# A change to a kernel

A Trainium2 kernel in raw Bass. Each change is traced through the code before it is run; then its result is given, and at the end why.

## The inputs

From the reference program:

~~~python
D_MODEL = 1024
BATCH = 1
SEQ = 256
DEPTH = 1
DEC_BATCH = 8
DEC_SEQ = 8
PAST_LEN = 2048
PAGE_SIZE = 128
MIX_WIDTH = D_MODEL
ATTN_WIDTH = MIX_WIDTH // 2
CONV_CH = MIX_WIDTH - ATTN_WIDTH
N_HEADS = 8
HEAD_DIM = ATTN_WIDTH // N_HEADS
MOBA_BLOCK = 256
MOBA_TOPK = 3
Q_CHUNK = 32
CONV_K = 31
GN_GROUPS = 8
D_FF = ((8 * D_MODEL // 3 + 255) // 256) * 256
DEEPNORM_ALPHA = (2.0 * DEPTH) ** 0.25
DEEPNORM_BETA = (8.0 * DEPTH) ** -0.25
LN_EPS = 1e-5
NEG_INF = -1e30
kernel_name = 'hymba_moba_conformer_macaron_decoder_step'
_drawn_inputs = setup_inputs
def setup_inputs(seed: int = 0) -> dict:
    key = jax.random.key(seed)
    ks = jax.random.split(key, 32)
    n_pages = PAST_LEN // PAGE_SIZE
    n_pool = (DEC_BATCH * n_pages * 5) // 4
    f32 = jnp.float32
    def nrm(k, shape, s):
        return jax.random.normal(k, shape, f32) * s
    w_in = nrm(ks[8], (DEPTH, D_MODEL, 3 * ATTN_WIDTH + 2 * CONV_CH), D_MODEL ** -0.5)
    w_in = w_in.at[:, :, 2 * ATTN_WIDTH:3 * ATTN_WIDTH].multiply(DEEPNORM_BETA)
    page_table = jax.random.permutation(ks[5], n_pool)[:DEC_BATCH * n_pages].reshape(DEC_BATCH, n_pages).astype(jnp.int32)
    return {
        'x_prompt': nrm(ks[0], (BATCH, SEQ, D_MODEL), 1.0),
        'x_sample': nrm(ks[1], (DEC_BATCH, DEC_SEQ, D_MODEL), 1.0),
        'cache_k': nrm(ks[2], (DEPTH, n_pool, N_HEADS, PAGE_SIZE, HEAD_DIM), 1.0),
        'cache_v': nrm(ks[3], (DEPTH, n_pool, N_HEADS, PAGE_SIZE, HEAD_DIM), 1.0),
        'state_conv': nrm(ks[4], (DEPTH, DEC_BATCH, CONV_K - 1, CONV_CH), 1.0),
        'page_table': page_table,
        'c_prompt': nrm(ks[6], (BATCH, D_MODEL), 1.0),
        'c_sample': nrm(ks[7], (DEC_BATCH, D_MODEL), 1.0),
        'w_ada': nrm(ks[9], (DEPTH, D_MODEL, 9 * D_MODEL), D_MODEL ** -0.5),
        'b_ada': nrm(ks[10], (DEPTH, 9 * D_MODEL), 0.02),
        'ffn1_wg': nrm(ks[11], (DEPTH, D_MODEL, D_FF), D_MODEL ** -0.5),
        'ffn1_wu': nrm(ks[12], (DEPTH, D_MODEL, D_FF), D_MODEL ** -0.5),
        'ffn1_wd': nrm(ks[13], (DEPTH, D_FF, D_MODEL), D_FF ** -0.5 * DEEPNORM_BETA),
        'w_in': w_in,
        'w_dw': nrm(ks[14], (DEPTH, CONV_K, CONV_CH), CONV_K ** -0.5),
        'b_dw': nrm(ks[15], (DEPTH, CONV_CH), 0.02),
        'gn_g': 1.0 + nrm(ks[16], (DEPTH, CONV_CH), 0.05),
        'gn_b': nrm(ks[17], (DEPTH, CONV_CH), 0.02),
        'beta_attn': 1.0 + nrm(ks[18], (DEPTH, ATTN_WIDTH), 0.05),
        'beta_conv': 1.0 + nrm(ks[19], (DEPTH, CONV_CH), 0.05),
        'w_out': nrm(ks[20], (DEPTH, MIX_WIDTH, D_MODEL), MIX_WIDTH ** -0.5 * DEEPNORM_BETA),
        'ffn2_wg': nrm(ks[21], (DEPTH, D_MODEL, D_FF), D_MODEL ** -0.5),
        'ffn2_wu': nrm(ks[22], (DEPTH, D_MODEL, D_FF), D_MODEL ** -0.5),
        'ffn2_wd': nrm(ks[23], (DEPTH, D_FF, D_MODEL), D_FF ** -0.5 * DEEPNORM_BETA),
        'ln_g': 1.0 + nrm(ks[24], (DEPTH, 3, D_MODEL), 0.05),
        'ln_b': nrm(ks[25], (DEPTH, 3, D_MODEL), 0.02),
    }
def setup_inputs(seed=0):
    import zlib
    import numpy as np
    out = dict(_drawn_inputs(seed))
    spreads = {}
    factors = {'b_dw': 8.0, 'gn_g': 7.606, 'gn_b': 22.089, 'beta_attn': 64.0, 'beta_conv': 8.0}
    for name, (base, spread) in spreads.items():
        noise = np.random.default_rng([zlib.crc32(name.encode()), seed]).standard_normal(out[name].shape)
        drawn = base * np.exp(spread * noise) if base else spread * noise
        out[name] = __import__('jax').numpy.asarray(drawn.astype(out[name].dtype))
    for name, factor in factors.items():
        out[name] = (out[name] * factor).astype(out[name].dtype)
    return out
~~~

## The kernel

This version passes the check below. Parts that the changes do not touch are left out, as marked.

~~~python
from contextlib import ExitStack
import numpy as np
import concourse.bass as bass
from concourse import mybir
F32 = mybir.dt.float32
F32R = mybir.dt.float32r
I32 = mybir.dt.int32
U32 = mybir.dt.uint32
ALU = mybir.AluOpType
ACT = mybir.ActivationFunctionType
AX = mybir.AxisListType.X
P = 128
D = 1024
NCH = D // P
SEQ = 256
DB, DT = 8, 8
NS = DB * DT
T = SEQ + NS
NH, HD = 8, 64
AW = NH * HD
NHP = AW // P
CC = 512
NCC = CC // P
TAPS = 31
ST = TAPS - 1
PAST, PAGE, BLK = 2048, 128, 256
NPG = PAST // PAGE
NBLK = PAST // BLK
NPOOL = 160
# ... lines 30 to 34 left out
UC = 256
RING = 4
UMAX = NCH * UC
CB = ST + SEQ + DB * (ST + DT)
SB = ST + DT
QPITCH = P + DT
QB = 64 + P + DT + NHP * 2 * QPITCH
C_ID, C_LN, C_GN, C_REL, C_SEL = 0, P, 2 * P, 3 * P, 6 * P
# ... lines 43 to 58 left out
    for at, q0, keys in ((0, 0, P), (P, P, 2 * P)):
# ... lines 60 to 77 left out
ADA, UP1, DN1, WIN, WOUT, UP2, DN2 = (0, 0, 14), (14, 14, 44), (58, 58, 12), (70, 70, 10), (80, 144, 4), (84, 148, 22), (106, 170, 12)
KV0, KVN = 80, 64
ADAN = 9 * D // UC
# ... lines 81 to 84 left out
    before = KV0 // RING
# ... lines 86 to 94 left out
def build(nc, i, o):
    es = ExitStack()
    with es:
        def sb(name, shape, dt=F32, stack=es):
            return stack.enter_context(nc.sbuf_tensor(name, shape, dt))
        def sem(name):
            return es.enter_context(nc.semaphore(name))
        bank = es.enter_context(nc.psum_tensor("bank", [P, 8, 512], F32))
        con = sb("con", [P, C_N])
        xT = sb("xT", [P, NCH, T])
        yT = sb("yT", [P, NCH, T])
        mh = sb("mh", [P, NCH, T], F32R)
        ml = sb("ml", [P, NCH, T], F32R)
        adaT = sb("adaT", [P, 72, 9])
        raw = sb("raw", [P, RING, UMAX])
# ... lines 110 to 116 left out
        pages = sb("pages", [1, DB * NPG], I32)
        tmp = sb("tmp", [P, 4, T])
# ... lines 119 to 122 left out
        with ExitStack() as scope:
            xrow = sb("xrow", [P, 3, D], F32, scope)
            prow = sb("prow", [P, 4, P], F32, scope)
        with ExitStack() as scope:
            yrow = sb("yrow", [P, 3, D], F32, scope)
        with ExitStack() as scope:
# ... lines 129 to 137 left out
            vtok = sb("vtok", [P, 2, AW], F32, scope)
            vsam = sb("vsam", [NS, AW], F32, scope)
# ... lines 140 to 143 left out
            gidf = sb("gidf", [P, 2, 8], F32, scope)
            hit = sb("hit", [P, 2, 8, 3], F32, scope)
            ebase = sb("ebase", [P, 2, 8], F32, scope)
            bmax = sb("bmax", [P, 2, 9], F32, scope)
            nmax = sb("nmax", [P, 2], F32, scope)
# ... lines 149 to 162 stand in the diff
        ktok = pT[:, 1024:2048].rearrange("p (g c) -> p g c", g=2)
        csam = tmp[:, :, :].rearrange("p a t -> p (a t)")[0:NS, 2 * T:2 * T + CC]
        tmp2 = tmp[:, 2:4, :].rearrange("p a t -> p (a t)")
# ... lines 166 to 170 left out
        ident = con[:, C_ID:C_ID + P]
        lnones = con[:, C_LN:C_LN + P]
        gnones = con[:, C_GN:C_GN + P]
        ld_c, c_t = sem("ld_c"), sem("c_t")
        ld_con, ld_par, ld_x, ld_pages, ld_state = sem("ld_con"), sem("ld_par"), sem("ld_x"), sem("ld_pages"), sem("ld_state")
        raw_in = [sem(f"raw_in{k}") for k in range(RING)]
        w_hi, w_lo, w_used = sem("w_hi"), sem("w_lo"), sem("w_used")
        par_t, x_t, c_silu, c_hi, c_lo, par_ready, x_in = (sem(n) for n in ("par_t", "x_t", "c_silu", "c_hi", "c_lo", "par_ready", "x_in"))
        ada_row, ada_t, ada_out = (sem(n) for n in ("ada_row", "ada_t", "ada_out"))
        m_ready, mh_ready, ml_ready, ax_ready, y_ready = (sem(n) for n in ("m_ready", "mh_ready", "ml_ready", "ax_ready", "y_ready"))
# ... lines 181 to 191 left out
        tok_t, tok_out, st_t, st_in, gl_t, gl_out = (sem(n) for n in ("tok_t", "tok_out", "st_t", "st_in", "gl_t", "gl_out"))
        pad_ready, conv_ready = sem("pad_ready"), sem("conv_ready")
        ps_mm, ps_ready, pmax_ready, pexp, pp_ready, pp_t, pp_out, pv_mm, pv_out = (
# ... lines 195 to 199 left out
        kt_ready, kt_hi, kt_lo, k_used, s_evac, own_ready, eb_ready, ex_ready, p_ready, pt_ready, pt_evac, v_used, av_evac = (
# ... lines 201 to 203 left out
        gm_mm, gc_ready, gq_ready, gv_mm, gs_ready, gx_ready, gy_ready = (
            sem(n) for n in ("gm_mm", "gc_ready", "gq_ready", "gv_mm", "gs_ready", "gx_ready", "gy_ready"))
        out_t, out_row, stored = sem("out_t"), sem("out_row"), sem("stored")
# ... lines 207 to 212 stand in the diff
            if ffn == 0:
                with eng.Fori(0, 3) as g:
                    for n in range(3):
                        body(1 + 3 * g + n, 1 + n)
            else:
                with eng.Fori(0, 4) as g:
                    body(1 + 2 * g, 1)
                    body(2 + 2 * g, 2)
                body(9, 9)
# ... lines 222 to 227 stand in the diff
            def slot_of(phase, u):
                return (phase[1] + u) % RING
            def load(phase, u, src, size, wait, turns=0):
                if wait is not None:
                    sp.wait_ge(*wait)
                k = slot_of(phase, u)
                sp.dma_start(raw[:, k, 0:size].rearrange("p (k c) -> p k c", c=UC), src).then_inc(raw_in[k], 16)
# ... lines 235 to 263 left out
            for u, b in enumerate(WIN_ORDER):
                load(WIN, u, cols(i["w_in"], slice(UC * b, UC * b + UC)), NCH * UC, w_free(WIN, u))
            sp.wait_ge(w_used, DN1[0] + DN1[2])
# ... lines 267 to 282 stand in the diff
                        wait = (kt_ready, 16 * j + 2 * (k - RING) + 2)
                    elif j_is_1:
# ... lines 285 to 299 stand in the diff
            load_down(DN2, 1)
            for tt in range(3):
                n = P if tt < 2 else NS
                sp.wait_ge(out_row, 2 * tt + 2)
                dst = o["y_prompt"][0, P * tt:P * tt + P, :] if tt < 2 else o["y_sample"].rearrange("b t f -> (b t) f")
                sp.dma_start(dst, yrow[0:n, tt, :]).then_inc(stored, 16)
            sp.wait_ge(stored, 16 * (1 + 3))
            sp.wait_ge(stored_early, 16 * N_EARLY)
        @block.gpsimd
        def _(pool):
# ... lines 310 to 324 left out
            for c in range(NCC):
                acc = yT[:, NCC + c, :]
                sam = cbuf[:, c, ST + SEQ:CB].rearrange("p (b k) -> p b k", b=DB)
                for k in range(TAPS):
# ... lines 329 to 334 left out
                    if k:
                        pool.wait_ge(pool_step, steps)
                        last = k == TAPS - 1
# ... lines 338 to 342 left out
        def _(act):
# ... lines 344 to 357 left out
            for n, name in enumerate(("b_dw", "gn_g", "gn_b", "beta_attn", "beta_conv")):
                act.dma_start(prow[4 * n:4 * n + 4, 1, :], i[name].rearrange("o (r f) -> (o r) f", f=P)).then_inc(ld_par, 16)
            act.dma_start(prow[0:TAPS * NCC, 2, :], i["w_dw"].rearrange("o k (r f) -> (o k r) f", f=P)).then_inc(ld_par, 16)
# ... lines 361 to 363 left out
            act.copy(chl[:, :, 0:9].rearrange("p k r -> p r k"), cT[:, :].rearrange("p (r k) -> p r k", r=9)).then_inc(c_hi, 1)
            for u in range(3):
                hi(ADA, u)
            def ada_rows(a, a_, used):
                act.wait_ge(w_used, used)
# ... lines 369 to 374 stand in the diff
                    hi(ADA, u + 3)
                else:
                    hi(UP1, u + 3 - ADA[2])
                if u == X_AT:
                    for n in range(6):
                        act.wait_ge(x_t, n + 1)
                        tt, half = n // 2, n % 2
# ... lines 382 to 391 stand in the diff
                def body(pair, pair_):
                    more = per * (pair - pair_)
# ... lines 394 to 429 left out
            def norm(n):
                for q in range(4):
# ... lines 432 to 434 left out
                    act.activation(tmp[:, 2 * (q % 2):2 * (q % 2) + 2, :], yT[:, 2 * q:2 * q + 2, :], ACT.Square).then_inc(sq_ready, 1)
                act.wait_ge(var_ready, n + 1)
                act.activation(tmp[:, 0, :], bank[:, 1, 0:T], ACT.Sqrt, bias=con[:, C_EPS:C_EPS + 1]).then_inc(std_ready, 1)
                for q in range(NCH):
                    act.wait_ge(xn_ready, 4 * n + q // 2 + 1)
                    act.activation(xT[:, q, :], yT[:, q, :], ACT.Identity, scale=par1[:, 72 + 8 * n + q:73 + 8 * n + q],
                                   bias=par1[:, 96 + 8 * n + q:97 + 8 * n + q]).then_inc(x_ready, 1)
                    if n < 2 and q >= 1:
                        act.wait_ge(m_ready, 8 * (1 + 2 * n) + q)
                        act.copy(mh[:, q - 1, :], yT[:, q - 1, :]).then_inc(mh_ready, 1)
# ... lines 445 to 451 stand in the diff
            for u, b in enumerate(WIN_ORDER):
                for cc in range(2):
# ... lines 454 to 456 left out
                    if c >= 16:
                        act.activation(yT[:, c - 16, :], src, ACT.Sigmoid).then_inc(sig_ready, 1)
                    elif c < 4:
                        act.mul(uT[:, c, :], src, HD ** -0.5).then_inc(u_out, 1)
                    elif c < 12:
                        act.copy(uT[:, c, :], src).then_inc(u_out, 1)
# ... lines 463 to 474 left out
            act.copy(gsam.rearrange("p c (b t) -> p c b t", b=DB),
                     cbuf[:, :, ST + SEQ:CB].rearrange("p c (b k) -> p c b k", b=DB)[:, :, :, ST:SB]).then_inc(gs_copy, 1)
            act.wait_ge(gl_t, 1)
            act.copy(cout, bank[0:ST, 6, :]).then_inc(gl_out, 1)
            act.wait_ge(gl_t, 2)
            act.copy(csam, bank[0:NS, 7, :]).then_inc(gl_out, 1)
            act.wait_ge(u_out, 12)
            act.wait_ge(q_zero, 4)
            act.copy(khn, uT[:, 4:8, SEQ:T])
            act.copy(qh, uT[:, 0:NHP, SEQ:T]).then_inc(qs_hi, 1)
            act.wait_ge(qs_hi, 1)
# ... lines 486 to 521 stand in the diff
                elif b2:
                    act.wait_ge(own_ready, 2 * j + 1)
                else:
                    act.wait_ge(own_ready, 2 * j)
                for r in range(2):
                    for e in range(2):
                        at = 64 * r + QPITCH * e
                        ins = act.copy(qbh[64 * r:64 * r + 64, at:at + NHP * 2 * QPITCH].rearrange("p (m c) -> p m c", m=NHP)[:, :, 0:DT],
# ... lines 530 to 535 stand in the diff
                         bank[:, 7, 0:NS].rearrange("p (b m t) -> p m b t", b=2, m=NHP)).then_inc(av_evac, 1)
            def pair_body(j, first=False, last=False):
                for k in range(8):
                    for hf in range(2):
                        act.wait_ge(kt_ready, 16 * j + 2 * k + hf + 1)
# ... lines 541 to 554 stand in the diff
                act.wait_ge(pt_ready, 5 * j + 5)
                act.copy(po[:, :], bank[0:NS, 6, 0:2 * P]).then_inc(pt_evac, 1)
                if not first:
                    attn_out(j - 1)
            act.wait_ge(stored_early, 16 * N_EARLY)
            pair_body(0, first=True)
# ... lines 561 to 566 stand in the diff
            for c in range(NCC):
                act.wait_ge(gv_mm, c + 1)
                act.activation(tmp[:, c, :], bank[:, 4 + c, 0:T], ACT.Sqrt, bias=con[:, C_EPS:C_EPS + 1]).then_inc(gs_ready, 1)
            for c in range(NCC):
                act.wait_ge(gx_ready, c + 1)
                act.activation(tmp[:, c, :], yT[:, NCC + c, :], ACT.Silu, scale=par2[:, 4 + c:5 + c], bias=par2[:, 8 + c:9 + c]).then_inc(gy_ready, 1)
            for n, c in enumerate(MIX_ORDER):
                act.wait_ge(m_ready, 16 + n + 1)
# ... lines 575 to 583 stand in the diff
                else:
                    hi(UP2, u - 2)
# ... lines 586 to 589 left out
            for n in range(6):
# ... lines 591 to 593 left out
                act.copy(yrow[0:w, tt, 512 * half:512 * half + 512], bank[0:w, 2 + n, :]).then_inc(out_row, 1)
        @block.vector
        def _(dve):
            step = [0]
            def link(ins):
                ins.then_inc(dve_step, 1)
                step[0] = step[0] + 1
                dve.wait_ge(dve_step, step[0])
            def lo(phase, u, size=NCH * UC, more=0):
                k = (phase[1] + u) % RING
                dve.wait_ge(w_hi, phase[0] + u + 1 + more)
                dve.tensor_tensor(wlo[:, slot_w(phase, u), 0:size], raw[:, k, 0:size], whi[:, slot_w(phase, u), 0:size].bitcast(F32),
                                  ALU.subtract).then_inc(w_lo, 1)
            def lo_down(phase, u):
                lo(phase, u, DN_CHUNKS[u % 3] * UC)
# ... lines 609 to 614 stand in the diff
            dve.tensor_copy(dwT[:, :], bank[:, 1, 256:380]).then_inc(par_ready, 1)
# ... lines 616 to 623 stand in the diff
                                  par1[:, bass.ds(2 * a, 2)].unsqueeze(2).to_broadcast([P, 2, 9]), ALU.add).then_inc(ada_out, 1)
# ... lines 625 to 646 stand in the diff
                link(dve.tensor_tensor(samples(y), samples(x), per_seq(sc), ALU.mult))
                dve.tensor_tensor(samples(y), samples(y), per_seq(sh), ALU.add).then_inc(m_ready, 1)
            def low(n, count):
                dve.wait_ge(mh_ready, count)
                dve.tensor_tensor(ml[:, n, :], yT[:, n, :], mh[:, n, :].bitcast(F32), ALU.subtract).then_inc(ml_ready, 1)
            def add_residual(sub, n, src, ready):
# ... lines 653 to 656 left out
                dve.tensor_tensor(samples(yT[:, n, :]), samples(yT[:, n, :]), samples(xT[:, n, :]), ALU.add).then_inc(y_ready, 1)
# ... lines 658 to 705 left out
            def norm(n):
                dve.wait_ge(mean_ready, n + 1)
                dve.wait_ge(y_ready, 8 * (n + 1))
                for q in range(4):
                    y = yT[:, 2 * q:2 * q + 2, :]
                    dve.tensor_tensor(y, y, bank[:, 0:1, 0:T].to_broadcast([P, 2, T]), ALU.subtract).then_inc(yc_ready, 1)
# ... lines 712 to 714 left out
                def scale(q):
                    y = yT[:, 2 * q:2 * q + 2, :]
                    dve.tensor_tensor(y, y, tmp[:, 1:2, :].to_broadcast([P, 2, T]), ALU.mult).then_inc(xn_ready, 1)
                scale(0)
                for q in range(NCH):
                    if q % 2 == 0 and q < 6:
# ... lines 721 to 737 stand in the diff
            half_gate(2)
            down(0, DN1, WIN, 0)
            norm(0)
            for u, b in enumerate(WIN_ORDER):
                if u + 3 < WIN[2]:
                    lo(WIN, u + 3)
                if u in (2, 3):
                    for cc in range(2):
# ... lines 746 to 749 left out
                        dve.tensor_tensor(cbuf[:, c, ST:ST + SEQ], src[:, 0:SEQ], yT[:, c, 0:SEQ], ALU.mult)
                        dve.tensor_tensor(cbuf[:, c, ST + SEQ:CB].rearrange("p (b k) -> p b k", b=DB)[:, :, ST:SB],
# ... lines 752 to 774 stand in the diff
            dve.wait_ge(qs_lo, 1)
            dve.wait_ge(ko_hi, 1)
# ... lines 777 to 779 left out
            def q_low(j, b2, first=False):
# ... lines 781 to 783 left out
                for r in range(2):
                    for e in range(2):
                        at = 64 * r + QPITCH * e
# ... lines 787 to 789 left out
            def score_chunk(j, g):
# ... lines 791 to 793 left out
                sc = s[:, b2, P * n:P * n + 512].rearrange("p (n k) -> p n k", n=4)
# ... lines 795 to 799 left out
            def attn_rows(j):
                for b2 in range(2):
                    dve.wait_ge(acc_ready, 2 * j + b2 + 1)
                    for g in range(4):
                        rr = slice(32 * g, 32 * g + 32)
                        acc = bank[rr, 2 * b2 + g % 2, :].rearrange("p (h r d) -> p h r d", h=4, r=2)[:, :, g // 2, :]
                        ins = dve.tensor_tensor(ahead[rr, b2], acc, con[rr, C_HEAD:C_HEAD + 4].unsqueeze(2).to_broadcast([32, 4, HD]), ALU.mult)
                    link(ins)
                    dve.tensor_reduce(arow[:, b2, :], ahead[:, b2].rearrange("p h d -> p d h"), AX, ALU.add).then_inc(arow_ready, 1)
            def pair_body(j, first=False, last=False):
# ... lines 810 to 847 left out
                for b2 in range(2):
                    sc = s[:, b2, 0:PAST // 2].rearrange("p (n k) -> p n k", n=NBLK)
# ... lines 850 to 870 left out
            for c in range(NCC):
                dve.wait_ge(gm_mm, c + 1)
                y = yT[:, NCC + c, :]
                dve.tensor_tensor(y, y, bank[:, 4 + c, 0:T], ALU.subtract).then_inc(gc_ready, 1)
            for c in range(NCC):
# ... lines 876 to 878 left out
                dve.tensor_tensor(y, y, tmp[:, c, :], ALU.mult).then_inc(gx_ready, 1)
            for c in range(NCC):
                dve.wait_ge(gy_ready, c + 1)
                dve.tensor_scalar(yT[:, NCC + c, :], tmp[:, c, :], par2[:, 16 + c:17 + c], None, ALU.mult).then_inc(m_ready, 1)
# ... lines 883 to 891 stand in the diff
                dve.tensor_scalar(yT[:, c, :], yT[:, c, :], par2[:, 12 + c:13 + c], None, ALU.mult).then_inc(m_ready, 1)
                if c:
                    low(c - 1, 16 + NCC + c)
            low(NHP - 1, 24)
# ... lines 896 to 908 left out
        @block.tensor
        def _(pe):
# ... lines 911 to 920 stand in the diff
                for n in range(6):
                    tt, half = n // 2, n % 2
                    w = P if tt < 2 else NS
                    if n >= 4:
                        pe.wait_ge(x_in, n - 3)
# ... lines 926 to 928 left out
            def ada_turn(a, a_):
                pe.wait_ge(ada_row, a + 1)
                if a_ >= 2:
                    pe.wait_ge(ada_out, a - 1)
                for cc in range(2):
                    ins = pe.matmul(bank[:, 6 + a_ % 2, 9 * cc:9 * cc + 9], rows[:, a_ % 2, P * cc:P * cc + P], con[0:18, C_SEL:C_SEL + 9],
                                    start=True, stop=True)
                ins.then_inc(ada_t, 1)
            def ada_product(a, a_, slot, ready):
# ... lines 938 to 940 left out
                for kk in range(NCH):
                    for x, w in enumerate((whi, wlo)):
                        ins = pe.matmul(bank[0:18, 4 + a_ % 2, 0:UC], chl[:, kk, :], w[:, slot, UC * kk:UC * kk + UC],
                                        start=(kk == 0 and x == 0), stop=(kk == NCH - 1 and x == 1))
                ins.then_inc(w_used, 1)
# ... lines 946 to 951 stand in the diff
                    turn_x()
            def product(b, slot, cc, parts, start=True, stop=True, ready=None):
                for n, (kk, h_, l_) in enumerate(parts):
                    if ready is not None:
# ... lines 956 to 963 left out
            def up(ffn, phase, ml0):
                gr, sr, ur, hr = g_ready[ffn], silu_ready[ffn], u_ready[ffn], h_ready[ffn]
                per = stride(ffn)
                def body(pair, pair_):
                    for x in range(2):
# ... lines 969 to 978 left out
                        if ffn == 0:
                            ada_product(ADA[2] + 2 * pair + x, ADA[2] + 2 * pair_ + x, slot_w(phase, u_ + 1), phase[0] + u + 2)
                up_pairs(pe, ffn, body)
                if ffn == 0:
# ... lines 983 to 992 stand in the diff
                            pe.wait_ge(y_ready, n0 + 2 * (nb - 2) + cc + 1)
                        ready = (lambda n: pe.wait_ge(hlr, 8 * third + n + 1)) if nb == 0 and cc == 0 else None
# ... lines 995 to 1048 left out
            def prompt_qk(h):
                r = slice(64 * (h % 2), 64 * (h % 2) + 64)
                if h >= 2:
                    pe.wait_ge(ps_ready, h - 1)
                q, k = uT[r, h // 2, :], uT[r, 4 + h // 2, :]
                pe.matmul(bank[:, h % 2, 0:P], q[:, 0:P], k[:, 0:P], start=True, stop=True)
                pe.matmul(bank[:, h % 2, P:3 * P], q[:, P:2 * P], k[:, 0:2 * P], start=True, stop=True).then_inc(ps_mm, 1)
            def prompt_turn(h):
                pe.wait_ge(pp_ready, h + 1)
# ... lines 1058 to 1064 stand in the diff
                if h >= 4:
                    pe.wait_ge(pv_out, h // 2 - 1)
                r = slice(64 * (h % 2), 64 * (h % 2) + 64)
                b = 4 + h // 2 % 2
                v = [vtok[:, n, HD * h:HD * h + HD] for n in range(2)]
                p_ = ppT[:, h % 2, :]
                pe.matmul(bank[r, b, 0:P], v[0], p_[:, 0:P], start=True, stop=True)
                pe.matmul(bank[r, b, P:2 * P], v[0], p_[:, P:2 * P], start=True, stop=False)
                pe.matmul(bank[r, b, P:2 * P], v[1], p_[:, 2 * P:3 * P], start=False, stop=True).then_inc(pv_mm, 1)
# ... lines 1074 to 1084 stand in the diff
                if hf == 0 and k % 4 == 0:
                    pe.wait_ge(q_lo, 2 * j + b2 + 1)
                if hf == 0 and k % 2 == 0 and not (first and g < 2):
# ... lines 1088 to 1101 left out
            def page_view(k, pp, h):
                at = 1024 * pp + P * h
# ... lines 1104 to 1106 left out
            def pair_keys(j, kv4, turns, first=False):
                for k in range(8):
                    raw_wait(k, kv4, turns)
                    for hf in range(2):
                        if not (first and k == 0):
                            pe.wait_ge(kt_lo, 16 * j + 2 * k + hf - 1)
                        for h in range(4 * hf, 4 * hf + 4):
                            for pp in range(2):
                                at = BLK * (h % 2) + P * pp
# ... lines 1116 to 1145 left out
            def pair_values(j, kv4, turns, between=None):
                pe.wait_ge(pt_evac, 5 * j + 5)
                for k in range(8):
                    c, b2 = k % 4, k // 4
                    raw_wait(k, kv4, turns)
                    for pp in range(2):
                        n = NBLK * b2 + 2 * c + pp
                        for hf in range(2):
                            at = 1024 * pp + 512 * hf
                            ins = pe.matmul(bank[:, 2 * b2 + hf, :], pT[:, P * n:P * n + P], raw[:, k % RING, at:at + 512],
                                            start=(c == 0 and pp == 0), stop=False)
                    ins.then_inc(v_used, 1)
                    if between is not None and k in between:
                        between[k]()
                    if c == 3:
                        for hf in range(2):
                            ins = pe.matmul(bank[:, 2 * b2 + hf, :].rearrange("p (h r d) -> p h r d", h=4, r=2)[:, :, 0, :],
                                            po[:, P * b2:P * b2 + P], vsam[:, 256 * hf:256 * hf + 256].rearrange("k (h d) -> k h d", h=4),
                                            start=False, stop=True)
                        ins.then_inc(acc_ready, 1)
            def attn_turn(j, first=False):
                if not first:
                    pe.wait_ge(av_evac, j)
                for b2 in range(2):
                    pe.wait_ge(arow_ready, 2 * j + b2 + 1)
                    for e in range(2):
                        cols = con[:, C_SUM:C_SUM + NS].rearrange("p (m e t) -> p m e t", m=NHP, e=2)[:, :, e, :]
                        at = 32 * b2
# ... lines 1174 to 1192 left out
            pe.wait_ge(pt_evac, 20)
            pe.wait_ge(conv_ready, NCC)
            pe.wait_ge(av_evac, 3)
            for c in range(NCC):
                pe.matmul(bank[:, 4 + c, 0:T], gnones, yT[:, NCC + c, :], start=True, stop=True).then_inc(gm_mm, 1)
            for c in range(NCC):
                pe.wait_ge(gq_ready, c + 1)
                pe.matmul(bank[:, 4 + c, 0:T], gnones, tmp[:, c, :], start=True, stop=True).then_inc(gv_mm, 1)
            pair_values(3, 14, 0)
            attn_turn(3)
            for u in range(WOUT[2]):
                pe.wait_ge(w_lo, WOUT[0] + u + 1)
                for cc in range(2):
                    if u >= 2:
# ... lines 1207 to 1231 left out
    arrays, ins, outs = {}, {}, {}
# ... lines 1233 to 1235 left out
        ins[name] = nc.dram_tensor(f"in_{name}", a.shape, mybir.dt.from_np(a.dtype), kind="ExternalInput").ap()
# ... lines 1237 to 1241 left out
~~~

## The check

Each version is built for the chip and then run in the instruction-level simulator with its race detector on. The run must end, and the outputs must be finite and agree with the reference within bounds. A version can fail by a data race, a semaphore race, a deadlock, NaN or inf, wrong values, a read of memory that it has not written, or a refusal by the build. The simulator fills memory that was never written with NaN and refuses most reads of bytes that still belong to an earlier tile.

## Change 1, to the kernel above

~~~diff
--- before.py
+++ after.py
@@ -149,14 +149,14 @@
             ebias = sb("ebias", [P, 2], F32, scope)
             rt = sb("rt", [P, 2], F32, scope)
             ri = sb("ri", [P, 2], F32, scope)
-            pm = sb("pm", [P, 2, 2], F32, scope)
-            pz = sb("pz", [P, 2, 2], F32, scope)
-            pr = sb("pr", [P, 2, 2], F32, scope)
+            ps_ = sb("ps_", [P, 3, 3 * P], F32, scope)
+            pm = sb("pm", [P, 3, 2], F32, scope)
+            pz = sb("pz", [P, 3, 2], F32, scope)
+            pr = sb("pr", [P, 3, 2], F32, scope)
         khn, kln, qh, ql = (t_[:, n, 0:NHP * NS].rearrange("p (m t) -> p m t", m=NHP)
                             for t_, n in ((mh, 0), (ml, 0), (mh, 1), (ml, 1)))
         sflat = s[:, :, :].rearrange("p b c -> p (b c)")
         strow = pT[0:4 * ST, 0:2 * CC].rearrange("p (g c) -> p g c", g=2)
-        ps_ = sflat[:, 0:768].rearrange("p (a c) -> p a c", a=2)
         ksam = sflat[0:NS, 768:768 + AW]
         cout = sflat[0:ST, 1280:1280 + CC]
         ppT = pT[:, 0:768].rearrange("p (a c) -> p a c", a=2)
@@ -207,6 +207,9 @@
         stored_early = sem("stored_early")
         N_EARLY = 1 + 3 * DB + 4
         X_AT = 4
+        MOD_AT = 10
+        def mod_chunks(u):
+            return range(2 * (u - MOD_AT), 2 * (u - MOD_AT) + 2) if MOD_AT <= u < MOD_AT + 4 else ()
         block = es.enter_context(nc.Block())
         def up_pairs(eng, ffn, body):
             body(0, 0)
@@ -222,6 +225,17 @@
             body(10, 10)
         def stride(ffn):
             return 4 if ffn == 0 else 2
+        def load_pages(eng, cache, seq, c, k, which, wait):
+            engine = mybir.EngineType.SP if eng is nc.sync else mybir.EngineType.Activation
+            page = [nc.values_load(pages[0:1, bass.ds(NPG * seq + 4 * c + x, 1)], engines=[engine], min_val=0, max_val=NPOOL - 1,
+                                   skip_runtime_bounds_check_because="a page table holds indices into the pool, as the reference reads it")
+                    for x in which]
+            if wait is not None:
+                eng.wait_ge(*wait)
+            for x, at in zip(which, page):
+                eng.dma_start(raw[64 * (x % 2):64 * (x % 2) + 64, k % RING, 1024 * (x // 2):1024 * (x // 2) + 1024]
+                              .rearrange("p (h f) -> p h f", h=NH),
+                              i["cache_" + cache][0][bass.ds(at, 1)].rearrange("a h (p r) d -> p (a h) (r d)", r=2)).then_inc(raw_in[k % RING], 16)
         @block.sync
         def _(sp):
             sp.dma_start(con[:, :], i["consts"]).then_inc(ld_con, 16)
@@ -267,16 +281,25 @@
             for g in range(2):
                 sp.dma_start(strow[:, g, :], i["state_conv"][0, 4 * g:4 * g + 4].rearrange("b k c -> (b k) c")).then_inc(ld_state, 16)
             sp.wait_ge(ld_pages, 16)
-            def load_pages(cache, seq, c, k, wait):
-                sp.wait_ge(*wait)
-                for x in range(4):
-                    page = sp.value_load(pages[0:1, bass.ds(NPG * seq + 4 * c + x, 1)], min_val=0, max_val=NPOOL - 1)
-                    sp.dma_start(raw[64 * (x % 2):64 * (x % 2) + 64, k % RING, 1024 * (x // 2):1024 * (x // 2) + 1024]
-                                 .rearrange("p (h f) -> p h f", h=NH),
-                                 cache[0][bass.ds(page, 1)].rearrange("a h (p r) d -> p (a h) (r d)", r=2)).then_inc(raw_in[k % RING], 16)
+            def store_rows():
+                sp.wait_ge(tok_out, 6)
+                sp.wait_ge(gl_out, 2)
+                for t_, name in ((vtok, "v_prompt_new"), (ktok, "k_prompt_new")):
+                    for pg in range(2):
+                        sp.dma_start(o[name][0, 0, pg].rearrange("h p d -> p h d"), t_[:, pg, :].rearrange("p (h d) -> p h d", h=NH)).then_inc(stored_early, 16)
+                for b in range(DB):
+                    r = slice(DT * b, DT * b + DT)
+                    sp.dma_start(o["v_sample_new"][0, b].rearrange("h t d -> t h d"), vsam[r, :].rearrange("t (h d) -> t h d", h=NH)).then_inc(stored_early, 16)
+                    sp.dma_start(o["k_sample_new"][0, b].rearrange("h t d -> t h d"), ksam[r, :].rearrange("t (h d) -> t h d", h=NH)).then_inc(stored_early, 16)
+                    sp.dma_start(o["conv_sample_new"][0, b, ST - DT:ST, :], csam[r, :]).then_inc(stored_early, 16)
+                sp.dma_start(o["conv_prompt_new"][0, 0], cout).then_inc(stored_early, 16)
             for k in range(8):
-                load_pages(i["cache_k"], k // 4, k % 4, k,
+                load_pages(sp, "k", k // 4, k % 4, k, range(4) if k < RING else (0, 1),
                            (w_lo, WIN[0] + WIN[2] - RING + k + 1) if k < RING else (kt_ready, 2 * (k - RING) + 2))
+                if k == RING - 1:
+                    store_rows()
+            def sp_pages(cache, seq, c, k, wait):
+                load_pages(sp, cache, seq, c, k, (0, 1), wait)
             def kv_round(j, j_is_1):
                 for k in range(8):
                     if k >= RING:
@@ -285,15 +308,15 @@
                         wait = (kt_ready, 2 * (k + RING) + 2)
                     else:
                         wait = (v_used, 8 * (j - 2) + k + RING + 1)
-                    load_pages(i["cache_k"], 2 * j + k // 4, k % 4, k, wait)
+                    sp_pages("k", 2 * j + k // 4, k % 4, k, wait)
                 for k in range(8):
                     wait = (kt_ready, 16 * j + 2 * (k + RING) + 2) if k < RING else (v_used, 8 * (j - 1) + k - RING + 1)
-                    load_pages(i["cache_v"], 2 * (j - 1) + k // 4, k % 4, k, wait)
+                    sp_pages("v", 2 * (j - 1) + k // 4, k % 4, k, wait)
             kv_round(1, True)
             with sp.Fori(2, 4) as j:
                 kv_round(j, False)
             for k in range(8):
-                load_pages(i["cache_v"], 6 + k // 4, k % 4, k, (v_used, 8 * 2 + k + RING + 1) if k < RING else (v_used, 24 + k - RING + 1))
+                sp_pages("v", 6 + k // 4, k % 4, k, (v_used, 8 * 2 + k + RING + 1) if k < RING else (v_used, 24 + k - RING + 1))
             for u in range(WOUT[2]):
                 load(WOUT, u, cols(i["w_out"], slice(UC * u, UC * u + UC)), NCH * UC, (v_used, 24 + RING + u + 1))
             load_up(UP2, 1)
@@ -369,6 +392,10 @@
                 if a_ >= 2:
                     act.wait_ge(ada_t, a - 1)
                 act.copy(rows[:, a_ % 2, :], bank[0:18, 4 + a_ % 2, 0:UC]).then_inc(ada_row, 1)
+            def split_m(u):
+                for n in mod_chunks(u):
+                    act.wait_ge(m_ready, n + 1)
+                    act.copy(mh[:, n, :], yT[:, n, :]).then_inc(mh_ready, 1)
             for u in range(ADA[2]):
                 ada_rows(u, u, u + 1)
                 if u + 3 < ADA[2]:
@@ -382,10 +409,8 @@
                         w = P if tt < 2 else NS
                         act.copy(xT[:, 4 * half:4 * half + 4, P * tt:P * tt + w],
                                  bank[:, n % 4, :].rearrange("p (c t) -> p c t", t=P)[:, :, 0:w]).then_inc(x_in, 1)
-            def split_m(n0):
-                for n in range(NCH):
-                    act.wait_ge(m_ready, n0 + n + 1)
-                    act.copy(mh[:, n, :], yT[:, n, :]).then_inc(mh_ready, 1)
+                split_m(u - 1)
+            split_m(ADA[2] - 1)
             def up(ffn, phase, down):
                 gr, sr, hr, hhr = g_ready[ffn], silu_ready[ffn], h_ready[ffn], hh_ready[ffn]
                 per = stride(ffn)
@@ -445,7 +470,6 @@
                 if n < 2:
                     act.wait_ge(m_ready, 8 * (2 + 2 * n))
                     act.copy(mh[:, 7, :], yT[:, 7, :]).then_inc(mh_ready, 1)
-            split_m(0)
             up(0, UP1, DN1)
             down(DN1, WIN)
             norm(0)
@@ -486,36 +510,29 @@
             for e in range(2):
                 ins = act.copy(koh[0:64, :, :].rearrange("p (m e) t -> p m e t", e=2)[:, :, e, :], khn[64 * e:64 * e + 64, :, :].bitcast(F32))
             ins.then_inc(ko_hi, 1)
-            act.wait_ge(tok_out, 6)
-            act.wait_ge(gl_out, 2)
-            for t_, name in ((vtok, "v_prompt_new"), (ktok, "k_prompt_new")):
-                for pg in range(2):
-                    act.dma_start(o[name][0, 0, pg].rearrange("h p d -> p h d"), t_[:, pg, :].rearrange("p (h d) -> p h d", h=NH)).then_inc(stored_early, 16)
-            for b in range(DB):
-                r = slice(DT * b, DT * b + DT)
-                act.dma_start(o["v_sample_new"][0, b].rearrange("h t d -> t h d"), vsam[r, :].rearrange("t (h d) -> t h d", h=NH)).then_inc(stored_early, 16)
-                act.dma_start(o["k_sample_new"][0, b].rearrange("h t d -> t h d"), ksam[r, :].rearrange("t (h d) -> t h d", h=NH)).then_inc(stored_early, 16)
-                act.dma_start(o["conv_sample_new"][0, b, ST - DT:ST, :], csam[r, :]).then_inc(stored_early, 16)
-            act.dma_start(o["conv_prompt_new"][0, 0], cout).then_inc(stored_early, 16)
             def prompt_exp(h):
                 act.wait_ge(pmax_ready, h + 1)
                 for q, (a, b) in enumerate(((0, P), (P, 3 * P))):
-                    ins = act.activation(ps_[:, h % 2, a:b], ps_[:, h % 2, a:b], ACT.Exp, bias=pm[:, h % 2, q:q + 1],
-                                         accum_out=pz[:, h % 2, q:q + 1])
+                    ins = act.activation(ps_[:, h % 3, a:b], ps_[:, h % 3, a:b], ACT.Exp, bias=pm[:, h % 3, q:q + 1],
+                                         accum_out=pz[:, h % 3, q:q + 1])
                 ins.then_inc(pexp, 1)
             def prompt_turned(h):
                 act.wait_ge(pp_t, h + 1)
                 if h >= 2:
                     act.wait_ge(pv_mm, h - 1)
                 act.copy(ppT[:, h % 2, :], bank[:, 2 + h % 2, 0:384]).then_inc(pp_out, 1)
-                if h % 2:
-                    act.wait_ge(pv_mm, h + 1)
-                    act.copy(yT[:, h // 2, 0:SEQ], bank[:, 4 + h // 2 % 2, 0:SEQ]).then_inc(pv_out, 1)
+            def prompt_out(m):
+                act.wait_ge(pv_mm, 2 * m + 2)
+                act.copy(yT[:, m, 0:SEQ], bank[:, 4 + m % 2, 0:SEQ]).then_inc(pv_out, 1)
+            prompt_exp(0)
+            prompt_exp(1)
             for h in range(NH):
-                prompt_exp(h)
-                if h:
-                    prompt_turned(h - 1)
-            prompt_turned(NH - 1)
+                if h + 2 < NH:
+                    prompt_exp(h + 2)
+                prompt_turned(h)
+                if h and h % 2 == 0:
+                    prompt_out(h // 2 - 1)
+            prompt_out(NHP - 1)
             def q_high(j, b2, first=False):
                 if first:
                     act.wait_ge(qs_hi, 1)
@@ -530,6 +547,8 @@
                                        qh[64 * e:64 * e + 64, :, bass.ds(DT * (2 * j + b2), DT)].bitcast(F32))
                 ins.then_inc(q_hi, 1)
             q_high(0, 0, True)
+            def act_pages(cache, seq, c, k, wait=None):
+                load_pages(act, cache, seq, c, k, (2, 3), wait)
             def attn_out(j):
                 act.wait_ge(at_mm, j + 1)
                 act.copy(yT[:, 0:NHP, bass.ds(SEQ + 2 * DT * j, 2 * DT)].rearrange("p m (b t) -> p m b t", b=2),
@@ -541,14 +560,34 @@
                         if hf == 0 and not (first and k < 2):
                             act.wait_ge(k_used, 8 * j + k - 1)
                         act.copy(kh[:, k % 2, 2 * hf:2 * hf + 2, :], bank[:, 2 * hf:2 * hf + 2, :]).then_inc(kt_hi, 1)
+                    if k < RING:
+                        act_pages("k", 2 * j + (k + RING) // 4, k, k)
+                    elif first:
+                        act_pages("k", 2, k - RING, k)
+                    else:
+                        act_pages("v", 2 * (j - 1), k - RING, k)
                     if k == 4:
                         q_high(j, 1)
+                def behind_values(k):
+                    wait = (v_used, 8 * (j - 1) + k + 1)
+                    if k < RING:
+                        act_pages("v", 2 * (j - 1) + 1, k, k, wait)
+                    elif last:
+                        act_pages("v", 2 * j, k - RING, k, wait)
+                    else:
+                        act_pages("k", 2 * (j + 1), k - RING, k, wait)
+                if not first:
+                    for k in range(3):
+                        behind_values(k)
                 act.wait_ge(eb_ready, j + 1)
                 for b2 in range(2):
                     ins = act.activation(s[:, b2, :], s[:, b2, :], ACT.Exp, bias=ebias[:, b2:b2 + 1], accum_out=rt[:, b2:b2 + 1])
                 ins.then_inc(ex_ready, 1)
                 if not last:
                     q_high(j + 1, 0)
+                if not first:
+                    for k in range(3, 8):
+                        behind_values(k)
                 for r in range(4):
                     act.wait_ge(pt_ready, 5 * j + r + 1)
                     act.copy(pT[:, 512 * r:512 * r + 512], bank[:, 4 + r % 2, :]).then_inc(pt_evac, 1)
@@ -561,6 +600,8 @@
             with act.Fori(1, 3) as j:
                 pair_body(j)
             pair_body(3, last=True)
+            for k in range(RING):
+                act_pages("v", 7, k, k, (v_used, 24 + k + 1))
             for c in range(NCC):
                 act.wait_ge(gc_ready, c + 1)
                 act.activation(tmp[:, c, :], yT[:, NCC + c, :], ACT.Square).then_inc(gq_ready, 1)
@@ -575,9 +616,9 @@
                 act.copy(mh[:, c, :], yT[:, c, :]).then_inc(mh_ready, 1)
                 if n == NCC - 1:
                     act.wait_ge(k_used, 32)
+                    attn_out(3)
                     hi(WOUT, 0)
                     hi(WOUT, 1)
-                    attn_out(3)
             for u in range(WOUT[2]):
                 if u < 2:
                     hi(WOUT, u + 2)
@@ -609,6 +650,8 @@
             dve.wait_ge(c_hi, 1)
             dve.tensor_tensor(chl[:, :, 9:18].rearrange("p k r -> p r k"), cT[:, :].rearrange("p (r k) -> p r k", r=9),
                               chl[:, :, 0:9].rearrange("p k r -> p r k").bitcast(F32), ALU.subtract).then_inc(c_lo, 1)
+            for u in range(3):
+                lo(ADA, u)
             dve.wait_ge(par_t, 1)
             dve.tensor_copy(par1[:, :], bank[:, 1, 0:120]).then_inc(par_ready, 1)
             dve.tensor_copy(par2[:, :], bank[:, 1, 128:148])
@@ -616,8 +659,6 @@
             dve.wait_ge(par_ready, 2)
             one = par1[:, 0:72].rearrange("p (a b n) -> p a b n", a=3, b=3)[:, :, 1, :]
             link(dve.tensor_scalar(one, one, 1.0, None, ALU.add))
-            for u in range(3):
-                lo(ADA, u)
             def ada_turn(a, a_):
                 dve.wait_ge(ada_t, a + 1)
                 dve.tensor_tensor(adaT[:, bass.ds(2 * a, 2), :], bank[:, 6 + a_ % 2, 0:18].rearrange("p (c r) -> p c r", c=2),
@@ -625,22 +666,13 @@
             def half_gate(sub):
                 g = adaT[:, (3 * sub + 2) * NCH:(3 * sub + 3) * NCH, :]
                 link(dve.tensor_scalar(g, g, 0.5, None, ALU.mult))
-            for u in range(ADA[2]):
-                if u + 3 < ADA[2]:
-                    lo(ADA, u + 3)
-                else:
-                    lo(UP1, u + 3 - ADA[2])
-                if u >= 1:
-                    ada_turn(u - 1, u - 1)
-            dve.wait_ge(ada_out, 12)
-            half_gate(0)
             def samples(ap):
                 return ap[:, SEQ:T].rearrange("p (b t) -> p b t", b=DB)
             def vec(sub, kind, n):
                 return adaT[:, (3 * sub + kind) * NCH + n, :]
             def per_seq(v):
                 return v[:, 1:9].unsqueeze(2).to_broadcast([P, DB, DT])
-            def modulate(sub, n, count):
+            def modulate(sub, n):
                 x, y = xT[:, n, :], yT[:, n, :]
                 sc, sh = vec(sub, 1, n), vec(sub, 0, n)
                 dve.tensor_scalar(y[:, 0:SEQ], x[:, 0:SEQ], sc[:, 0:1], sh[:, 0:1], ALU.mult, ALU.add)
@@ -721,17 +753,29 @@
                         scale(q // 2 + 1)
                     if n < 2:
                         dve.wait_ge(x_ready, 8 * n + q + 1)
-                        modulate(n + 1, q, None)
+                        modulate(n + 1, q)
                         if q:
                             low(q - 1, 8 * (n + 1 + (n == 1)) + q)
                 if n < 2:
                     low(7, 8 * (n + 1 + (n == 1)) + 8)
-            dve.wait_ge(x_in, 6)
-            for n in range(NCH):
-                modulate(0, n, None)
-                if n:
-                    low(n - 1, n)
-            low(7, 8)
+            for u in range(ADA[2]):
+                if u + 3 < ADA[2]:
+                    lo(ADA, u + 3)
+                else:
+                    lo(UP1, u + 3 - ADA[2])
+                if u >= 1:
+                    ada_turn(u - 1, u - 1)
+                if u == MOD_AT:
+                    dve.wait_ge(ada_out, 8)
+                    dve.wait_ge(x_in, 6)
+                for n in mod_chunks(u):
+                    modulate(0, n)
+                for n in mod_chunks(u - 1):
+                    low(n, n + 1)
+            for n in mod_chunks(ADA[2] - 1):
+                low(n, n + 1)
+            dve.wait_ge(ada_out, 12)
+            half_gate(0)
             up(0, UP1, DN1)
             ada_turn(ADAN - 1, ADAN - 1)
             dve.wait_ge(ada_out, ADAN)
@@ -752,23 +796,24 @@
                                           samples(src), samples(yT[:, c, :]), ALU.mult).then_inc(glu_ready, 1)
             def prompt_scores(h):
                 dve.wait_ge(ps_mm, h + 1)
-                if h >= 2:
-                    dve.wait_ge(pp_t, h - 1)
-                sc = ps_[:, h % 2, :]
+                if h >= 3:
+                    dve.wait_ge(pp_t, h - 2)
+                sc = ps_[:, h % 3, :]
                 dve.scalar_tensor_tensor(sc, con[:, C_REL:C_REL + 384], 2.0 ** -(h + 1), bank[:, h % 2, 0:384], ALU.mult, ALU.add).then_inc(ps_ready, 1)
                 dve.wait_ge(ps_ready, h + 1)
-                dve.tensor_reduce(pm[:, h % 2, 0:1], sc[:, 0:P], AX, ALU.max, negate=True)
-                dve.tensor_reduce(pm[:, h % 2, 1:2], sc[:, P:3 * P], AX, ALU.max, negate=True).then_inc(pmax_ready, 1)
+                dve.tensor_reduce(pm[:, h % 3, 0:1], sc[:, 0:P], AX, ALU.max, negate=True)
+                dve.tensor_reduce(pm[:, h % 3, 1:2], sc[:, P:3 * P], AX, ALU.max, negate=True).then_inc(pmax_ready, 1)
             def prompt_probs(h):
                 dve.wait_ge(pexp, h + 1)
-                link(dve.reciprocal(pr[:, h % 2, :], pz[:, h % 2, :]))
-                dve.tensor_scalar(ps_[:, h % 2, 0:P], ps_[:, h % 2, 0:P], pr[:, h % 2, 0:1], None, ALU.mult)
-                dve.tensor_scalar(ps_[:, h % 2, P:3 * P], ps_[:, h % 2, P:3 * P], pr[:, h % 2, 1:2], None, ALU.mult).then_inc(pp_ready, 1)
+                link(dve.reciprocal(pr[:, h % 3, :], pz[:, h % 3, :]))
+                dve.tensor_scalar(ps_[:, h % 3, 0:P], ps_[:, h % 3, 0:P], pr[:, h % 3, 0:1], None, ALU.mult)
+                dve.tensor_scalar(ps_[:, h % 3, P:3 * P], ps_[:, h % 3, P:3 * P], pr[:, h % 3, 1:2], None, ALU.mult).then_inc(pp_ready, 1)
+            prompt_scores(0)
+            prompt_scores(1)
             for h in range(NH):
-                prompt_scores(h)
-                if h:
-                    prompt_probs(h - 1)
-            prompt_probs(NH - 1)
+                if h + 2 < NH:
+                    prompt_scores(h + 2)
+                prompt_probs(h)
             dve.wait_ge(qs_hi, 1)
             dve.tensor_tensor(kln, uT[:, 4:8, SEQ:T], khn.bitcast(F32), ALU.subtract)
             dve.tensor_tensor(ql, uT[:, 0:NHP, SEQ:T], qh.bitcast(F32), ALU.subtract).then_inc(qs_lo, 1)
@@ -883,9 +928,9 @@
                 if c:
                     low(NCC + c - 1, 16 + c)
             low(7, 16 + NCC)
+            attn_rows(3)
             lo(WOUT, 0)
             lo(WOUT, 1)
-            attn_rows(3)
             dve.wait_ge(av_evac, 4)
             dve.wait_ge(pv_out, 4)
             for c in range(NHP):
@@ -911,10 +956,11 @@
             pe.wait_ge(ld_con, 16)
             pe.wait_ge(ld_c, 32)
             pe.transpose(bank[:, 0, 384:456], prow[0:72, 3, :], ident[0:72, 0:72]).then_inc(c_t, 1)
-            pe.wait_ge(ld_par, 16 * 9)
-            pe.transpose(bank[:, 1, 0:120], prow[0:120, 0, :], ident[0:120, 0:120])
-            pe.transpose(bank[:, 1, 128:148], prow[0:20, 1, :], ident[0:20, 0:20])
-            pe.transpose(bank[:, 1, 256:380], prow[0:TAPS * NCC, 2, :], ident[0:124, 0:124]).then_inc(par_t, 1)
+            def turn_params():
+                pe.wait_ge(ld_par, 16 * 9)
+                pe.transpose(bank[:, 1, 0:120], prow[0:120, 0, :], ident[0:120, 0:120])
+                pe.transpose(bank[:, 1, 128:148], prow[0:20, 1, :], ident[0:20, 0:20])
+                pe.transpose(bank[:, 1, 256:380], prow[0:TAPS * NCC, 2, :], ident[0:124, 0:124]).then_inc(par_t, 1)
             def turn_x():
                 pe.wait_ge(ld_x, 32)
                 pe.wait_ge(par_ready, 2)
@@ -946,6 +992,8 @@
             pe.wait_ge(c_lo, 1)
             for u in range(ADA[2]):
                 ada_product(u, u, slot_w(ADA, u), u + 1)
+                if u == 1:
+                    turn_params()
                 if u >= 1:
                     ada_turn(u - 1, u - 1)
                 if u == X_AT:
@@ -983,10 +1031,10 @@
                     ada_turn(ADAN - 1, ADAN - 1)
             def down(ffn, phase, n0):
                 hlr = hl_ready[ffn]
-                if ffn == 0:
-                    pe.wait_ge(ada_out, ADAN)
                 for u in range(phase[2]):
                     nb, third = u // 3, u % 3
+                    if ffn == 0 and u == 3:
+                        pe.wait_ge(ada_out, ADAN)
                     pe.wait_ge(w_lo, phase[0] + u + 1)
                     for cc in range(2):
                         if nb >= 2 and third == 0:
@@ -1058,7 +1106,7 @@
                 if h >= 2:
                     pe.wait_ge(pp_out, h - 1)
                 for n in range(3):
-                    ins = pe.transpose(bank[:, 2 + h % 2, P * n:P * n + P], ps_[:, h % 2, P * n:P * n + P], ident)
+                    ins = pe.transpose(bank[:, 2 + h % 2, P * n:P * n + P], ps_[:, h % 3, P * n:P * n + P], ident)
                 ins.then_inc(pp_t, 1)
             def prompt_pv(h):
                 pe.wait_ge(pp_out, h + 1)
@@ -1074,11 +1122,14 @@
             pe.wait_ge(tok_out, 6)
             pe.wait_ge(st_in, 2)
             prompt_qk(0)
+            prompt_qk(1)
             for h in range(NH):
-                if h + 1 < NH:
-                    prompt_qk(h + 1)
+                if h + 2 < NH:
+                    prompt_qk(h + 2)
                 prompt_turn(h)
-                prompt_pv(h)
+                if h:
+                    prompt_pv(h - 1)
+            prompt_pv(NH - 1)
             def scores(j, k, hf, first):
                 g, b2 = k // 2, k // 4
                 pe.wait_ge(kt_lo, 16 * j + 2 * k + hf + 1)
~~~

### Trace

1. Hunks, in order.
- Buffers: `ps_` becomes its own [P,3,384] tensor; `pm`, `pz`, `pr` get three slots. The view of `s` is dropped.
- `mod_chunks(u)` is new, with `MOD_AT = 10`.
- `load_pages` becomes shared. It fills `raw` slot k%4 with pages `which`, each adding 16 to `raw_in[k % RING]`.
- SP: `store_rows` moves here from ACT. SP loads all four pages for k<4 of pair 0, and afterwards pages 0 and 1 only.
- ACT: `split_m` goes inside the ADA loop; the prompt loops run two heads ahead; `act_pages` loads pages 2 and 3 inside `pair_body` and after `pair_body(3, last=True)`; `attn_out(3)` now precedes `hi(WOUT, ..)`.
- DVE: `lo(ADA, 0..2)` comes earlier; `modulate` and `low` move into the ADA loop; prompt is reordered; `attn_rows(3)` precedes `lo(WOUT, ..)`.
- PE: `turn_params` runs after u=1; `down` waits for `ADAN` at u=3; prompt is reordered with h%3.

2. Space. `ps_` takes 3*384*4 = 4608 bytes per partition, and `pm`, `pz`, `pr` add 24 in all. The full total cannot be formed, since declarations are left out.

3. ADA start. Do the moved `lo` calls and `turn_params` form a cycle? DVE `lo(ADA, 0..2)` waits `w_hi` 1 to 3, set by ACT's `hi` calls after `c_hi`. PE products 0 and 1 need only those and `c_lo`, and then `turn_params` raises `par_t`. DVE waits `par_t` after the three `lo` calls. PE's `turn_x` at u=4 waits `par_ready` 2, which DVE gives before its loop. No cycle.

4. Early modulate. At u=10 DVE has traced `ada_turn(9)` and waits `ada_out` 8. Turns 0 to 7 fill columns 0..15 of `adaT`, which are shift and scale of sub 0. `x_in` 6 comes from ACT at u=4. ACT at u=11 runs `split_m(10)` and waits `m_ready` 1 and 2. DVE reaches these after `lo(ADA, 13)`, whose `w_hi` 14 ACT gave at u=10. DVE `low(0,1)` at u=11 wants `mh_ready` 1, and ACT gives it after `hi(UP1, 0)`, which DVE's `lo(UP1, 0)` wanted first. The last chunks 6 and 7 close through `split_m(ADA[2] - 1)`. `half_gate(0)` touches columns 16..23 only, after `ada_out` 12. Closed.

5. Prompt pipeline. DVE order is s0 s1 s2 p0 s3 p1 and so on. s3 waits `pp_t` 1: PE runs qk0 qk1 qk2 turn0, and turn0 needs `pp_ready` 1, from p0, which is before s3. Slot 3%3=0 is free after turn0. qk(2) waits `ps_ready` 1, so bank 0 has been read. ACT at h=2 runs `prompt_exp(4)`, `prompt_turned(2)`, `prompt_out(0)`; the last waits `pv_mm` 2. PE at h=2 does turn(2), then pv(1), which needs `pp_out` 2, already given. pv(4) waits `pv_out` 1, given by `prompt_out(0)`. Last trip: `prompt_pv(7)` gives `pv_mm` 8 and `prompt_out(3)` waits 8. Closed.

6. Stores on SP. `store_rows` waits `tok_out` 6 and `gl_out` 2, both raised by work that precedes pair 0. ACT still waits `stored_early` before `pair_body(0)` while `ksam` and `cout` lie in `s`. Their count stays 16*N_EARLY. Nothing in these rows needs the slots loaded after them.

7. Page table on ACT. `pages` is read by ACT with no printed `ld_pages` wait. SP waits `ld_pages` 16, then loads slot 0; PE consumes it, raises `kt_ready`, and ACT waits `kt_ready` before its first `act_pages`. The order is carried by that chain. The form of `nc.values_load` cannot be checked from printed lines.

8. Shared `raw_in`. Two queues now add to one semaphore, and a DMA's completion count is safe only when full, as the Trainium skill's DMA page says of two DMAs sharing a semaphore. Can a next round's increments fill a current wait? Round j, slot k: SP waits `kt_ready` 16j+2k+2 for chunk k+4, and ACT has waited the same value at hf=1. That value exists only after PE used the whole slot, which took all 64 increments. The two rounds cannot mix, if `raw_wait` (left out) wants the full 64.

9. Indices in `pair_body`. j=0, k=0..3: ACT loads K of seq 1, c=k; SP loads seq k//4=1, c=k%4. j=0, k=4..7: K of seq 2, c=0..3, matching `kv_round(1, True)`. j=1, k=4..7: V of seq 0, as SP's `kt_ready` 16+2(k+4)+2 for k<4. `behind_values(0..3)`: V of seq 1 after `v_used` 1..4, as SP. `behind_values(4..7)` for j=1: K of seq 4 after `v_used` 5..8; SP in `kv_round(2)` waits 8*0+k+5 = 5..8. For j=3: V of seq 6 after 21..24, as SP. Assignment agrees.

10. Does waiting on `v_used` before `eb_ready` block PE? Chunks 4, 5 and 6 are loaded before the exp, and chunk 7 after it. Whether PE or DVE needs chunk 7 before `eb_ready` depends on the PE pair body and DVE `pair_body`, which are left out. Left open.

11. The tail of ACT. After `pair_body(3, last=True)` ACT runs
`act_pages("v", 7, k, k, (v_used, 24 + k + 1))` for k=0..3, so its first wait is `v_used` >= 25. The only printed increment is `ins.then_inc(v_used, 1)` in `pair_values`, eight per pair. Pairs 0, 1 and 2 give 8, 16, 24. Value 25 is the first chunk of `pair_values(3, 14, 0)`. That agrees with SP, whose WOUT loads wait 24+4+u+1 = 29..32 for the same call.

12. Where does PE call it? The printed PE tail is, in order: `gm_mm` matmuls for four channels; then `pe.wait_ge(gq_ready, c + 1)` with the variance matmul raising `gv_mm`, four times; then `pair_values(3, 14, 0)`. So PE needs `gq_ready` 1 before it can produce `v_used` 25.

13. Who raises `gq_ready`? ACT: `act.activation(tmp[:, c, :], yT[:, NCC + c, :], ACT.Square).then_inc(gq_ready, 1)`, which stands after the new `act_pages` loop. ACT waits on its own stream at `v_used` 25 and never reaches Square. PE waits at `gq_ready` 1 with `v_used` at 24. DVE can raise `gc_ready` from `gm_mm`, but that helps neither. Could an earlier V chunk reach 25? SP raises no `v_used`. The cycle is closed on every schedule. Before the change SP did all four page loads, and ACT had no `v_used` wait here.

14. The reordered tail. DVE `low(7, 20)` needs `mh_ready` 20, given by ACT before `attn_out(3)`. Then `attn_rows(3)` waits `acc_ready` 8, PE's `attn_turn(3)` follows, and `attn_out(3)` gives `av_evac` 4. That part alone has no cycle, but it lies behind step 13.

15. Weighing. Earlier phases show no fault in the printed lines; step 10, `raw_wait` and the builder's call are unseen. The ACT wait for `v_used` 25 against PE's wait for `gq_ready` 1 is certain. Forecast: the kernel stops there, ACT and PE waiting on each other, with SP and DVE stuck behind them.

Verdict before the run: it deadlocks (chance of passing: 3 in 100).

### Result

The version deadlocked.

~~~text
DeadlockException: Deadlock detected!
simulate(): machine quiescent with 34 timeline(s) still parked — deadlock:
  core 0 I-11437: parked on SemWait { wait: SyncWait { sync_type: semaphore, id: 198, ant_name: Some("v_used"), wait_mode: sem_ge_imm, wait_value: Some(25), wait_reg: None }, receive_overhead_ns: 0 }
  core 0 I-11584: parked on SemWait { wait: SyncWait { sync_type: semaphore, id: 198, ant_name: Some("v_used"), wait_mode: sem_ge_imm, wait_value: Some(25), wait_reg: None }, receive_overhead_ns: 4 }
  core 0 I-2029: parked on SemWait { wait: SyncWait { sync_type: semaphore, id: 124, ant_name: Some("m_ready"), wait_mode: sem_ge_imm, wait_value: Some(32), wait_reg: None }, receive_overhead_ns: 35 }
  core 0 I-5466: parked on SemWait { wait: SyncWait { sync_type: semaphore, id: 207, ant_name: Some("gs_ready"), wait_mode: sem_ge_imm, wait_value: Some(1), wait_reg: None }, receive_overhead_ns: 7 }
[cut]
~~~

## Trying a fix

Step 13 found this fault. The message shows two streams parked on `v_used` 25 and one on `gs_ready` 1; the `gq_ready` wait that step names for PE is in the cut part. A repair must let ACT raise `gq_ready` 4 before its wait for 25.

~~~diff
--- before.py
+++ after.py
@@ -601,6 +601,4 @@
                 pair_body(j)
             pair_body(3, last=True)
-            for k in range(RING):
-                act_pages("v", 7, k, k, (v_used, 24 + k + 1))
             for c in range(NCC):
                 act.wait_ge(gc_ready, c + 1)
@@ -609,4 +607,6 @@
                 act.wait_ge(gv_mm, c + 1)
                 act.activation(tmp[:, c, :], bank[:, 4 + c, 0:T], ACT.Sqrt, bias=con[:, C_EPS:C_EPS + 1]).then_inc(gs_ready, 1)
+            for k in range(RING):
+                act_pages("v", 7, k, k, (v_used, 24 + k + 1))
             for c in range(NCC):
                 act.wait_ge(gx_ready, c + 1)
~~~

ACT now finishes Square and Sqrt first, so PE passes `gv_mm` 4 and enters `pair_values(3, 14, 0)`, whose first four chunks already have both halves of their pages. They give `v_used` 25 to 28, and ACT loads its halves before `attn_out(3)` needs them. Counts and space do not change. The risk is a race or a wrong page in the rest of the change, which the stop may have hidden; the traced orders make that less likely than a pass. Chance of passing: 80 in 100.

The patched version passed the check.

The run confirms that the deadlock is gone; the patched version was not run on a chip. The patch cures the fault and keeps every load. "A repair must let ACT raise `gq_ready` 4" is too strong: PE could instead run the variances after chunk 3, through the `between` argument of `pair_values`.

## Why change 1 failed

The rule comes from the code: engine streams run in order, and a wait ahead of the increment that its producer needs never ends. Before the change ACT had no `v_used` wait at this place, and SP, which raises nothing that PE's variances need, did the waiting. A chip would hang too. The Trainium skill's page on debugging hangs names unsatisfiable semaphore waits as a usual cause.

The trace in hindsight. The verdict was right. Step 13 decided it, on the counts of step 11 and the PE order of step 12. Step 11 compared ACT with SP's WOUT waits, 29 to 32, and passed over SP's V loads at 25 to 28, the first of which likely explains the second parked `v_used` 25.

Step 10 was left open on left-out lines. The message likely settles it: DVE at `gs_ready` 1 stands past `gm_mm`, which PE gives only after `pt_evac` 20, so pair 3's exp was passed. Step 7 rested on left-out producers of `kt_ready` and an unseen builder call, step 8 on `raw_wait`. The patched version clears both for the simulator.

To carry over. When loads with waits move onto a compute engine's queue, check for each wait whether its producer must first pass something that this engine issues later.
